# A change to a kernel

A Trainium2 kernel in raw Bass. Each change is traced through the code before it is run; then its result is given, and at the end why.

## The inputs

From the reference program:

~~~python
D_MODEL = 1024
BATCH = 1
SEQ = 256
DEPTH = 2
N_META = 16
N_MIXERS = 2
N_A_LAYERS = (DEPTH + 1) // 2
N_B_LAYERS = DEPTH // 2
DA_HEADS = 8
DA_HEAD_DIM = D_MODEL // (2 * DA_HEADS)
DA_V_DIM = 2 * DA_HEAD_DIM
Q_BLOCK = 128
SUBLN_EPS = 1e-5
RW_HEAD_DIM = 64
RW_HEADS = D_MODEL // RW_HEAD_DIM
RW_DECAY_LORA = 64
RW_AAA_LORA = 64
RW_GATE_LORA = 160
RW_N_MIX = 6
RW_LNX_EPS = 64e-5
D_FF = 2816
N_EXPERTS = 8
TOP_K = 2
D_FF_EXPERT = 3584
LN_EPS = 1e-5
DEEPNORM_ALPHA = (2.0 * DEPTH) ** 0.25
DEEPNORM_BETA = (8.0 * DEPTH) ** -0.25
N_HEADS = 8
HEAD_DIM = 128
ATTN_WIDTH = N_HEADS * HEAD_DIM
IDX_HEADS = 16
IDX_DIM = 64
TOPK_MAX = 256
D_RNN = 1408
RNN_BLOCKS = 16
RNN_BLOCK_DIM = D_RNN // RNN_BLOCKS
CONV_WIDTH = 4
LRU_C = 8.0
ROPE_THETA = 10000.0
NORM_EPS = 1e-6
SPLIT_SIZES = (ATTN_WIDTH, ATTN_WIDTH, ATTN_WIDTH, ATTN_WIDTH,
               IDX_HEADS * IDX_DIM, IDX_DIM, IDX_HEADS,
               D_RNN, D_RNN, D_MODEL, D_MODEL)
N_IN = sum(SPLIT_SIZES)
def setup_inputs(seed=0):
    out = dict(first_inputs(seed))
    for name, value in second_inputs(seed + 1).items():
        if name != "x":
            out[name + "_2"] = value
    return out
def setup_inputs(seed=0):
    import zlib
    import numpy as np
    out = dict(_drawn_inputs(seed))
    spreads = {}
    factors = {'attn_lam_q1': 3.078,
     'attn_lam_k2': 6.847,
     'attn_subln_g': 3.672,
     'rw_a0': 3.207,
     'rw_k_k': 4.384,
     'rw_lnx_g': 4.879,
     'rw_lnx_b': 3.946,
     'moe_b_router': 3.097,
     'norm_g_2': 3.511,
     'conv_b_2': 3.013,
     'b_rg_2': 8.0,
     'b_ig_2': 8.0,
     'final_g_2': 2.776}
    for name, (base, spread) in spreads.items():
        noise = np.random.default_rng([zlib.crc32(name.encode()), seed]).standard_normal(out[name].shape)
        drawn = base * np.exp(spread * noise) if base else spread * noise
        out[name] = __import__('jax').numpy.asarray(drawn.astype(out[name].dtype))
    for name, factor in factors.items():
        out[name] = (out[name] * factor).astype(out[name].dtype)
    return out
~~~

## The kernel

This version passes the check below. Parts that the changes do not touch are left out, as marked.

~~~python
import concourse.bass as bass
from concourse import mybir
from collections import Counter
import numpy as np
F32 = mybir.dt.float32
I32 = mybir.dt.int32
F32R = mybir.dt.float32r
ALU = mybir.AluOpType
ACT = mybir.ActivationFunctionType
AX = mybir.AxisListType.X
MUL, ADD, SUB, MAX = ALU.mult, ALU.add, ALU.subtract, ALU.max
D = 1024
KC = 8
NMETA = 16
SEQ = 256
T = NMETA + SEQ
ALPHA = 4.0 ** 0.25
QT = [(0, 96), (96, 96), (192, 80)]
CH = 55
# ... lines 20 to 26 stand in the diff
NEG = -1.0e30
TAKEN = -3.0e38
FFN = 2816
FE = 3584
NE = 8
RB = 88
# ... lines 33 to 47 left out
SIGNALS = {event: name for name, events in {
# ... lines 49 to 60 left out
    "route": "by_expert logits top_logit odds mk count flag ht ht_hi rank rows",
    "route_mm": "by_expert_mm logits_mm ht_mm count_mm rank_mm rows_mm",
    "b": "iq ik iwt plus plus_exp plus_log xr xr_zero q k iw conv rot spun scored log_a roots_in lru_out rnn_in mb gr ga ma bv lru "
         "index decays roots",
    "b_mm": "rot_mm index_mm lru_mm iw_mm b_scores_mm b_turned_mm b_o_mm",
    "b_attn": "b_max b_exps b_shares b_scores b_turned b_o o_hi o_lo b_top hc_hi hc_lo rnn ma_gate",
# ... lines 67 to 74 stand in the diff
        self.count, self.passed, self.last, self.side = Counter(), {}, None, ""
        self.piece = Counter()
    def sig(self, event, *key, sem=None, by=1):
        s = sem or f"{SIGNALS.get(event, event)}{self.side}_{self.name}"
        self.count[s] += by
        self.last = self.counted[(event, *key)] = (s, self.count[s])
        return self.sem(s), by
    def own(self):
        return self.sig("order", self.name, self.side, self.count[f"order{self.side}_{self.name}"])
    def also(self, event, *key):
        self.counted[(event, *key)] = self.last
    def wait_ge(self, token):
        if token is None or self.passed.get(token[0], 0) >= token[1]:
            return
        self.passed[token[0]] = token[1]
        self.e.wait_ge(self.sem(token[0]), token[1])
    def at(self, event, *key):
        if not self.known:
            return None
        return self.known[(event, *key)]
class Stream:
    def __init__(self, name, slots, parts, after=None):
        self.name, self.slots, self.parts, self.after = name, slots, parts, after
        self.loads, self.pieces, self.of = [], [], {}
# ... lines 99 to 113 left out
        before = m - len(self.slots)
# ... lines 115 to 119 left out
def bc(a, shape, axis):
    return a.unsqueeze(axis).to_broadcast(shape)
# ... lines 122 to 127 left out
def build(nc, A, out, known=None, stages=99):
    sems, counted = {}, {}
    def sem(name):
# ... lines 131 to 133 left out
    top = [-(-nc.sbuf_base // 32) * 32]
    END = 229368
    def at_offset(name, offset, cols, dt=F32):
        assert offset + 4 * cols <= END, (name, offset + 4 * cols, END)
        return nc.alloc_sbuf_tensor_at(name, [128, cols], dt, offset=offset)[:, :]
    def tile(name, cols, dt=F32):
        o = top[0]
        top[0] += -(-cols // 8) * 32
        return at_offset(name, o, cols, dt)
    def tile3(name, a, b, dt=F32):
        return tile(name, a * b, dt).rearrange("p (a b) -> p a b", a=a)
# ... lines 145 to 147 left out
    H = tile3("H", KC, T)
    flag = tile("flag", 1, I32)
    RAW_AT = top[0]
    RAW = [tile(f"raw{i}", 2048) for i in range(NRAW)]
    PARTS_AT = top[0]
# ... lines 153 to 158 stand in the diff
    one_of_8 = CB[:, 576:591]
    by_head = CB[:, 448:576].rearrange("p (f h) -> p f h", f=KC)
    def par(name, i=0, n=1, p=128):
# ... lines 162 to 168 left out
        before, holder[b] = holder.get(b), (event, *key)
# ... lines 170 to 208 left out
    for f0 in range(0, FFN // 128, 2):
# ... lines 210 to 222 left out
    def load(sp, st):
# ... lines 224 to 227 left out
        for view, src in st.loads[m][0]:
            sp.e.dma_start(view(st.slot(m)), src).then_inc(
                *sp.sig("raw", st.name, m, sem=f"raw_{st.name}{m % len(st.slots)}", by=16))
    def high(act, st):
# ... lines 232 to 240 left out
        act.e.activation(st.two(n)[0], st.raw(n), ACT.Copy).then_inc(*act.sig("hi", st.name, n, sem=f"hi_{st.name}"))
# ... lines 242 to 256 left out
    def project_unit(pe, st, event, i, m, X, Tn, x_event=None, b=None):
        n, (wh, wl) = piece(pe, st)
        b, before = bank(event, i, b=b)
# ... lines 260 to 267 left out
    def unsplit_units(pe, st, event, units, X, Tn, x_event=None):
# ... lines 269 to 288 left out
    def project_units(pe, st, event, items, X, Tn, x_event, banks=None):
        taken = []
        for j, (event, i) in enumerate(items):
            b, before = bank(event, i, b=banks[j] if banks else None)
            taken.append((event, i, b, before, *piece(pe, st)))
        for event, i, b, before, n, w in taken:
            if before:
                pe.wait_ge(pe.at(*before))
        def row(k, b, w):
            return mm3(pe.e, PS[:, b, 0:Tn], w[0][:, k, :], w[1][:, k, :], X[0][:, k, :], X[1][:, k, :], k == 0, k == KC - 1)
# ... lines 299 to 303 left out
        for event, i, b, before, n, w in taken:
# ... lines 305 to 310 left out
    def contract_pe(pe, st, event, nf, X, Tn, x_event=None, banks=None, layer=None):
# ... lines 312 to 336 left out
    def ps(event, *key, p=128, n=T):
        return PS[0:p, bank_of[(event, *key)], 0:n]
    top[0] = ARENA
    LNQ, LNR, LNS = tile3("ln_sq", KC, T), tile("ln_r", T), tile("ln_s", T)
    def busy_pe(pe, n, *key, at=None):
        b, before = bank("busy", *key, b=at)
# ... lines 343 to 347 left out
    def norm_pe(pe, key, after, Tn=T):
        b, before = bank("ln_sum", key)
# ... lines 350 to 355 left out
        b, before = bank("ln_var", key)
# ... lines 357 to 407 left out
    def split_act(act, event, x, hi, ev=None):
# ... lines 409 to 419 left out
    top[0] = ARENA
# ... lines 421 to 423 left out
    NP_ = 4
# ... lines 425 to 449 left out
    def attention_pe(pe):
# ... lines 451 to 468 left out
        def scores(n):
            h, i = ITEMS[n]
            q0, qn = QT[i]
# ... lines 472 to 480 left out
        def turned(n):
            h, i = ITEMS[n]
            q0, qn = QT[i]
# ... lines 484 to 520 left out
    def attention_act(act):
# ... lines 522 to 545 left out
        def exps(n):
            h, i = ITEMS[n]
            qn, s = QT[i][1], n % NP_
            act.wait_ge(act.at("row_max", n))
            for c in range(2):
                t = e.activation(at_e[s][0:qn, c, :], at_s[s][0:qn, c, :], ACT.Exp, bias=at_x[s][0:qn, 2 + c:3 + c],
                                 scale=0.125, accum_out=at_x[s][0:qn, 4 + c:5 + c])
            t.then_inc(*act.sig("exps", n))
        def turned(n):
            h, i = ITEMS[n]
            q0, qn = QT[i]
# ... lines 557 to 590 left out
    def attention_dve(dve):
# ... lines 592 to 616 left out
        def first(n):
            h, i = ITEMS[n]
            q0, qn = QT[i]
# ... lines 620 to 633 left out
        def second(n):
            h, i = ITEMS[n]
            qn, s = QT[i][1], n % NP_
# ... lines 637 to 684 left out
    top[0] = ARENA + 4 * (KC * T + 2 * T + 32)
# ... lines 686 to 691 left out
        for f0 in range(2, FFN // 128, 2):
# ... lines 693 to 700 left out
        for f0 in range(0, FFN // 128, 2):
# ... lines 702 to 717 left out
        for f0 in range(0, FFN // 128, 2):
# ... lines 719 to 736 left out
    top[0] = ARENA
# ... lines 738 to 748 left out
    def u_at(n):
        return ARENA + n * (-(-KC * TS // 8) * 32)
# ... lines 751 to 753 left out
    MIXED = {2: of_u("mix2", 11), 3: of_u("mix3", 4), 4: of_u("mix4", 5), 5: of_u("mix5", 0)}
# ... lines 755 to 765 left out
    def scan_tile(name, cols, at=None):
# ... lines 767 to 771 left out
    def heads3(name, n, at=None):
# ... lines 773 to 783 left out
        for x, (to, nm) in enumerate(((AKP, "akp"), (ARP, "arp"), (ABQ, "abq"))):
# ... lines 785 to 788 left out
    WAVES = [range(0, 4), range(4, 8), range(8, 10)]
# ... lines 790 to 842 left out
    def rwkv_pe(pe):
# ... lines 844 to 908 left out
        def take(event, *key, b=None):
            b, before = bank(event, *key, b=b)
            pe.wait_ge(pe.at(*before))
            return b
# ... lines 913 to 924 left out
        def forward(w):
            gs = WAVES[w]
# ... lines 927 to 934 left out
        def back(w):
            gs = WAVES[w]
# ... lines 937 to 1093 left out
    def rwkv_act(act):
# ... lines 1095 to 1126 left out
        for d in range(2):
# ... lines 1128 to 1131 left out
            for f in range(KC):
                e.activation(rw_a[d][:, f, 0:T], rw_a[d][:, f, 0:T], ACT.Identity, bias=less_ka[:, f:f + 1],
                             scale=par("k_a", f)).then_inc(*act.sig("k_part", d, f))
# ... lines 1135 to 1182 left out
        none = lambda *x: 0
# ... lines 1184 to 1214 left out
    def rwkv_dve(dve):
        e = dve.e
        def mix(i, k):
            X = MIXED[i][:, k, :]
# ... lines 1219 to 1342 left out
        def pre(g):
            d, ci = groups[g]
            for nm, dst, mk in (("akp", AKP, f"strict{d}"), ("arp", ARP, f"incl{d}"), ("abq", ABQ, f"neg{d}")):
# ... lines 1346 to 1350 left out
                e.tensor_tensor(dst[g % 2], ps56(nm, g), mask(mk), MUL).then_inc(*dve.sig(nm, g))
# ... lines 1352 to 1360 left out
        def grow(g):
# ... lines 1362 to 1365 left out
            e.tensor_tensor(sm[d], sm[d], bc(fac[d][:, :, ci if d == 0 else ci - 1], [128, KC, 64], 2), MUL).then_inc(
                *dve.sig("state", g + 2))
        none = lambda *x: 0
# ... lines 1369 to 1392 left out
        def y_low(f):
            dve.wait_ge(dve.at("x_hi", "rw_o", f))
            e.tensor_tensor(po_y[1][:, f, :], y[:, f, :], po_y[0][:, f, :].bitcast(F32), SUB).then_inc(*dve.sig("x_lo", "rw_o", f))
# ... lines 1396 to 1412 left out
    def rwkv_pool(pool):
# ... lines 1414 to 1420 left out
        e.tensor_tensor(bonus, bonus, bc(par("r_k", 0, 8), [128, KC, TS], 2), MUL).then_inc(*pool.sig("bonus"))
# ... lines 1422 to 1424 left out
    mcst = at_offset("c_moe", u_at(10) + 4 * 8192, 224)
# ... lines 1426 to 1428 left out
    CS_AT = u_at(3) - 16 * SEQ
    cs = [(at_offset(f"cos{i}", CS_AT + 8 * i * SEQ, SEQ), at_offset(f"sin{i}", CS_AT + (8 * i + 4) * SEQ, SEQ)) for i in range(2)]
    tri, iota_r, iota_p = mcst[:, 0:96], mcst[:, 96:96 + CAP], mcst[:, 192:193]
    top[0] = u_at(14)
    gt, rt = tile("gt", T), tile("rt", T)
    sc = [tile(f"sc{i}", 64) for i in range(3)]
# ... lines 1435 to 1452 stand in the diff
    top[0] = MOE_AT
    dh = tile3("dh", NF, T)
    dt_, ds_ = tile("dt", T), tile("ds", T)
    GB = at_offset("GB", u_at(0), KC * T).rearrange("p (a b) -> p a b", a=KC)
    def four_rows(slot):
        return slot.rearrange("p (k n) -> p k n", k=4)
    for e_ in range(NE):
# ... lines 1460 to 1468 left out
    def load_moe(sp):
# ... lines 1470 to 1475 left out
        if m >= len(SM.slots):
            sp.wait_ge(sp.at("used", "M", 2 * (m - len(SM.slots)) + 1))
        sp.e.dma_start(SM.slot(m), SM.loads[m][0][0][1]).then_inc(*sp.sig("raw", "M", m, sem=f"raw_M{m % len(SM.slots)}", by=16))
    def moe_load(pe, m):
        pe.wait_ge(pe.at("raw", "M", m))
        return four_rows(SM.slot(m))
    def moe_used(pe, m):
        return pe.sig("used", "M", 2 * m + 1, sem="used_M", by=2)
# ... lines 1484 to 1494 stand in the diff
        x.passed, x.side = seen, ""
    def rows_pe(pe, what, e_, src):
        b, before = bank(what, pe.side, e_)
        if before:
            pe.wait_ge(pe.at(*before))
        pe.wait_ge(pe.at("rows", 2, 1))
        pe.e.matmul(PS[:, b, 0:T], ident[0:NE, e_:e_ + 1].to_broadcast([NE, 128]), src[0:NE, :], start=True,
                    stop=True).then_inc(*pe.sig("row_mm", pe.side, what, e_))
    def moe_pe(pe):
# ... lines 1504 to 1507 left out
        b, before = bank("by_expert")
# ... lines 1509 to 1514 left out
        for i, (q0, qn) in enumerate(QT):
# ... lines 1516 to 1528 left out
        b, before = bank("count")
        pe.wait_ge(pe.at(*before))
        for i, (q0, qn) in enumerate(QT):
            pe.wait_ge(pe.at("mk", i))
# ... lines 1533 to 1535 left out
        for i, (q0, qn) in enumerate(QT):
# ... lines 1537 to 1543 left out
        for i, (q0, qn) in enumerate(QT):
            for x, src in enumerate((rk[i], sc[i][:, 56:64])):
# ... lines 1546 to 1548 left out
                e.transpose(PS[0:NE, b, 0:qn], src[0:qn], ident[0:qn, 0:qn]).then_inc(*pe.sig("rows_mm", i, x))
# ... lines 1550 to 1558 left out
    def dense_pe(pe):
        e = pe.e
        for e_ in range(NE):
            rows_pe(pe, "gate_row", e_, gt)
        for e_ in range(NE):
            for g, j in ((g, j) for g in range(NG) for j in range(2)):
                ms = [SM.of["in", e_, g, j, k] for k in range(2)]
                ws = [moe_load(pe, m) for m in ms]
                for x in range(4):
# ... lines 1568 to 1574 left out
                    t.then_inc(*(moe_used(pe, ms[1]) if x == 3 else pe.sig("dense_mm", e_, 4 * g + x, j)))
                pe.also("dense_mm", e_, 4 * g + 3, j)
            for half in range(2):
                bs = [bank("dense_out", e_, 4 * half + j) for j in range(4)]
                for f in range(NF):
                    m = SM.of["out", e_, half, f // 4]
                    w = moe_load(pe, m)[:, f % 4, :]
                    pe.wait_ge(pe.at("dense_in", e_, f, 1))
# ... lines 1583 to 1586 left out
                                     stop=f == NF - 1)
                    if f % 4 == 3:
                        t.then_inc(*moe_used(pe, m))
# ... lines 1590 to 1603 stand in the diff
        dve.wait_ge(dve.last)
        for e_ in range(NE):
            if e_:
                dve.wait_ge(dve.at("dense_out_mm", e_ - 1, KC - 1))
            for f in range(NF):
                dve.wait_ge(dve.at("dense_mm", e_, f, 1))
                dve.wait_ge(dve.at("dense_in", e_, f, 0))
                e.tensor_tensor(dh[:, f, :], dt_, ps("dense_in", e_, f, 1), MUL).then_inc(*dve.sig("dense_in", e_, f, 1))
            for i in range(KC):
                dve.wait_ge(dve.at("dense_out_mm", e_, i))
                x = acc[:, i, :] if e_ == 0 else ds_
                dve.wait_ge(dve.last)
                e.tensor_tensor(x, GB[:, e_, :], ps("dense_out", e_, i), MUL).then_inc(
                    *dve.sig("dense_out", e_, i))
                if e_:
                    dve.wait_ge(dve.last)
                    e.tensor_tensor(acc[:, i, :], acc[:, i, :], ds_, ADD).then_inc(*dve.own())
        dve.wait_ge(dve.last)
    def sparse_pe(pe):
        e = pe.e
        def take(event, *key):
            b, before = bank(event, *key)
            pe.wait_ge(pe.at(*before))
            return b
        def picked(e_):
            pe.wait_ge(pe.at("picks"))
            pe.wait_ge(pe.at("ht_zero"))
            pe.wait_ge(pe.at("ht", 2, 1))
            for hf in range(2):
                b = take("picked", e_, hf)
# ... lines 1634 to 1645 stand in the diff
                                    ident[0:CAP, 0:CAP])
                t.then_inc(*pe.sig("xe_mm", e_, hf))
        def scatter(e_):
            pe.wait_ge(pe.at("rank_row", "s", e_))
            for f in range(KC):
# ... lines 1651 to 1658 stand in the diff
            for f in range(4):
                t = e.transpose(PS[:, b, f * CAP:(f + 1) * CAP], hid[g % 2][0:CAP, f * 128:(f + 1) * 128],
                                ident[0:CAP, 0:CAP])
# ... lines 1662 to 1672 stand in the diff
            for g in range(NG):
                for what in ("gate", "up"):
                    pe.wait_ge(pe.at("x_lo", "xe", e_, 1))
                    b = take(what, "s", e_, g)
                    for k1 in range(0, KC, 2):
                        n, (wh, wl) = piece(pe, SM)
                        for k in range(2):
                            t = mm3(e, PS[0:CAP, b, :], xh[:, k1 + k, :], xl[:, k1 + k, :], wh[:, k, :], wl[:, k, :],
                                    k1 + k == 0, k1 + k == KC - 1)
                        t.then_inc(*used(pe, SM, n))
# ... lines 1683 to 1690 stand in the diff
                    n, (wh, wl) = piece(pe, SM)
                    pe.wait_ge(pe.at("mh", e_, f1 // 4))
                    for f in (f1, f1 + 1):
                        t = mm3(e, PS[0:CAP, b, :], mh[0][:, f, :], mh[1][:, f, :], wh[:, f - f1, :], wl[:, f - f1, :],
                                f == 0, f == NF - 1)
# ... lines 1696 to 1705 stand in the diff
        e = act.e
# ... lines 1707 to 1714 stand in the diff
            xh, xl = xe[e_ % 2]
            for hf in range(2):
                act.wait_ge(act.at("xe_mm", e_, hf))
                if e_ >= 2:
                    act.wait_ge(act.at("up.mm", "s", e_ - 2, NG - 1))
                e.activation(flat(xh[:, 4 * hf:4 * hf + 4, :]), ps("xe", e_, hf, n=4 * CAP), ACT.Copy).then_inc(
                    *act.sig("x_hi", "xe", e_, hf))
        def turned(e_, g):
            act.wait_ge(act.at("mh_mm", e_, g))
            if e_:
# ... lines 1725 to 1743 stand in the diff
                    turned(e_, g - 1)
                act.wait_ge(act.at("gate.mm", "s", e_, g))
                if g >= 2:
                    act.wait_ge(act.at("mh_mm", e_, g - 2))
                elif e_:
                    act.wait_ge(act.at("mh_mm", e_ - 1, NG - 1 if g % 2 == (NG - 1) % 2 else NG - 2))
                e.activation(hid[g % 2][0:CAP], ps("gate", "s", e_, g, p=CAP, n=512), ACT.Silu).then_inc(
                    *act.sig("gate", "s", e_, g))
                for n in range(4):
                    high(act, SM)
            for hf in range(2):
                for f1 in range(0, NF, 2):
# ... lines 1756 to 1773 stand in the diff
                o = slice(4 * hf, 4 * hf + 4)
                dve.wait_ge(dve.at("x_hi", "xe", e_, hf))
                e.tensor_tensor(flat(xl[:, o, :]), ps("xe", e_, hf, n=4 * CAP), flat(xh[:, o, :]).bitcast(F32), SUB).then_inc(
                    *dve.sig("x_lo", "xe", e_, hf))
                dve.also("xe", e_, hf)
# ... lines 1779 to 1811 stand in the diff
                for n in range(4):
                    low(dve, SM)
                if g:
                    turned(e_, g - 1)
                for n in range(4):
                    low(dve, SM)
                h = hid[g % 2][0:CAP]
# ... lines 1819 to 1845 stand in the diff
            x = sc[i][0:qn]
            act.wait_ge(act.at("top_logit", i))
            e.activation(x[:, 24:32], x[:, 0:8], ACT.Exp, bias=x[:, 16:17], accum_out=x[:, 17:18]).then_inc(*act.sig("odds", i))
        act.wait_ge(act.at("ht_zero"))
        for i, (q0, qn) in enumerate(QT):
            for hf in range(2):
                act.wait_ge(act.at("ht_mm", i, hf))
                e.activation(Ht[0][0:qn, i, hf * 512:(hf + 1) * 512], ps("ht", i, hf, p=qn, n=512), ACT.Copy).then_inc(
                    *act.sig("ht_hi", i, hf))
        act.wait_ge(act.at("rows", 2, 1))
# ... lines 1856 to 1859 left out
    def moe_dve(dve):
        e = dve.e
        X = [sc[i][0:qn] for i, (q0, qn) in enumerate(QT)]
        b = bank_of["logits",]
        own = [None] * 3
        for i in range(3):
            e.memset(rk[i], 0.0).then_inc(*dve.own())
        dve.wait_ge(dve.at("by_expert_mm"))
        e.tensor_copy(gt[0:NE], ps("by_expert", p=NE)).then_inc(*dve.sig("by_expert"))
        dve.wait_ge(dve.at("logits_mm"))
        dve.wait_ge(dve.last)
        for i, x in enumerate(X):
            e.tensor_tensor(x[:, 0:8], PS[0:QT[i][1], b, i * NE:(i + 1) * NE], par("b_router", 0, 8, QT[i][1]), ADD).then_inc(
# ... lines 1873 to 1903 left out
        for i, x in enumerate(X):
            dve.wait_ge(own[i])
            e.tensor_scalar(x[:, 40:48], x[:, 48:56], -1.0, None, ALU.is_equal).then_inc(*dve.sig("mk", i))
# ... lines 1907 to 1910 left out
        for i, x in enumerate(X):
            dve.wait_ge(own[i])
            dve.wait_ge(dve.at("mk", i))
# ... lines 1914 to 1919 left out
        e.tensor_copy(cn[:, 0:8], ps("count", n=8)).then_inc(*dve.sig("count"))
        dve.wait_ge(dve.last)
        e.tensor_reduce(cn[:, 8:9], cn[:, 0:8], AX, MAX).then_inc(*dve.own())
        dve.wait_ge(dve.last)
        e.tensor_scalar(flag, cn[:, 8:9], CAP + 0.5, None, ALU.is_gt).then_inc(*dve.sig("flag"))
        for i, (q0, qn) in enumerate(QT):
            for hf in range(2):
                c = slice(hf * 512, (hf + 1) * 512)
                dve.wait_ge(dve.at("ht_hi", i, hf))
                e.tensor_tensor(Ht[1][0:qn, i, c], ps("ht", i, hf, p=qn, n=512), Ht[0][0:qn, i, c].bitcast(F32), SUB).then_inc(
                    *dve.sig("ht", i, hf))
        for i, (q0, qn) in enumerate(QT):
# ... lines 1932 to 1934 left out
        for i, (q0, qn) in enumerate(QT):
            for x, dst in enumerate((rt, gt)):
                dve.wait_ge(dve.at("rows_mm", i, x))
                e.tensor_copy(dst[0:NE, q0:q0 + qn], ps("rows", i, x, p=NE, n=qn)).then_inc(*dve.sig("rows", i, x))
# ... lines 1939 to 1946 left out
    top[0] = ARENA
# ... lines 1948 to 1961 left out
    top[0] = B_AT = u_at(3)
# ... lines 1963 to 1972 left out
    top[0] = M1_AT
# ... lines 1974 to 1976 left out
    top[0] = XR_AT + NRB * (SEQ + 3) * 4
# ... lines 1978 to 1991 left out
    for n, f in ((n, f) for n in range(NRB) for f in range(NRC)):
        f0, f1 = max(n * RB, f * 128), min((n + 1) * RB, (f + 1) * 128)
# ... lines 1994 to 2004 left out
    top[0] = B_AT
# ... lines 2006 to 2071 left out
        b, before = bank("rms_sum", l)
# ... lines 2073 to 2104 left out
    def projected(pe, l, what, i, X=None, x_event=None, m=128, b=None):
        project_unit(pe, SB, what, (l, i), m, X or (hh, hl), SEQ, x_event, b)
    def psb(what, l, i, p=128):
        return ps(what, (l, i), p=p, n=SEQ)
    def second_pe(pe, l):
# ... lines 2110 to 2126 left out
        b, before = bank("iw", l)
# ... lines 2128 to 2134 left out
        def rotate(name, x, i, f0, n=2):
# ... lines 2136 to 2141 left out
        def index(i, h):
            nk, p0 = 128 * (i + 1), 64 * (h % 2)
            b, before = bank("index", l, i, h)
            pe.wait_ge(pe.at(*before))
            pe.wait_ge(pe.at("rot", l, "ik", 0))
            e.matmul(PS[:, b, 0:nk], iq[p0:p0 + 64, h // 2, i * 128:(i + 1) * 128], ik[p0:p0 + 64, 0, 0:nk], start=True,
                     stop=True).then_inc(*pe.sig("index_mm", l, i, h))
# ... lines 2149 to 2247 left out
    def second_act(act, l):
# ... lines 2249 to 2262 left out
        e0, ab, u1, mk_, ln = [spv[:, i, :] for i in range(5)]
# ... lines 2264 to 2274 left out
        def index(i, h):
            nk = 128 * (i + 1)
            act.wait_ge(act.at("index_mm", l, i, h))
            if i or h >= 2:
                act.wait_ge(act.at("scored", l, *divmod(16 * i + h - 2, 16)))
            elif h == 0:
                act.wait_ge(act.at("iw", l))
            e.activation(rel[h % 2][:, 0:nk], ps("index", l, i, h, n=nk), ACT.Relu).then_inc(*act.sig("index", l, i, h))
# ... lines 2283 to 2383 left out
    def second_dve(dve, l):
# ... lines 2385 to 2394 left out
        e0, ab, u1, mk_, ln, nsp_ = [spv[:, i, :] for i in range(6)]
# ... lines 2396 to 2436 left out
        def rotate(name, x, i, f0, n=2):
# ... lines 2438 to 2448 left out
        def index(i, h):
            nk = 128 * (i + 1)
            o, x = score[:, i, 0:nk], rel[h % 2][:, 0:nk]
            dve.wait_ge(dve.at("index", l, i, h))
            dve.wait_ge(dve.last)
            if h == 0:
                e.tensor_scalar(o, x, iw[:, i, h:h + 1], None, MUL).then_inc(*dve.sig("scored", l, i, h))
            else:
                e.scalar_tensor_tensor(o, x, iw[:, i, h:h + 1], o, MUL, ADD).then_inc(*dve.sig("scored", l, i, h))
# ... lines 2458 to 2498 left out
        def top(p):
# ... lines 2500 to 2617 left out
    def second_pool(pool, l):
        e = pool.e
        for n in range(NRB):
            for p, q_, f in BY_HEAD[n]:
                pool.wait_ge(pool.at("conv", l, f))
                e.dma_start(CX[p, n, :], C1[q_, f, :]).then_inc(*pool.sig("heads", l, by=16))
        for n in range(NRB):
            pool.wait_ge(pool.at("lru_out", l, n // 2))
            for p, q_, f in BY_HEAD[n]:
                e.dma_start(HC[q_, f, :], CX[p, n, :]).then_inc(*pool.sig("hc", l, by=16))
# ... lines 2628 to 2633 left out
    def m_low(pool, l, i):
        pool.wait_ge(pool.at("m_hi", l, i))
        pool.wait_ge(pool.at("m_sum", l, i))
        pool.e.tensor_tensor(k_r[:, i, :], M[:, i, :], q_r[:, i, :].bitcast(F32), SUB).then_inc(*pool.sig("m_lo", l, i))
    def sync(sp):
        e = sp.e
        for c in range(4):
            e.dma_start(flat(H[:, 2 * c:2 * c + 2, :]), A["hT"][:, 2 * c * T:(2 * c + 2) * T]).then_inc(
                *sp.sig("h_in", c, by=16, sem=f"h_in{c}"))
# ... lines 2643 to 2645 left out
        e.dma_start(PAR, A["par"]).then_inc(*sp.sig("consts", by=16))
        e.dma_start(CB, A["c_base"]).then_inc(*sp.sig("consts", by=16))
        load(sp, SQ)
        e.dma_start(flat(dist), A["c_dist"]).then_inc(*sp.sig("dist", by=16))
# ... lines 2650 to 2653 left out
        if stages < 3:
# ... lines 2655 to 2657 left out
            e.dma_start(out, H).then_inc(*sp.sig("out_dma", by=16))
            sp.wait_ge(sp.last)
            return
        while sp.piece["A"] < SA.of["rv", 0] + NRAW:
            load(sp, SA)
        sp.wait_ge(sp.at("h", 1, KC - 1))
# ... lines 2664 to 2669 stand in the diff
        if stages > 3:
            sp.wait_ge(sp.at("scan_mm", "y", len(groups) - 1))
            e.dma_start(turns.bitcast(I32), A["pos"]).then_inc(*sp.sig("c_moe", by=16))
            e.dma_start(mcst, A["c_moe"]).then_inc(*sp.sig("c_moe", by=16))
# ... lines 2674 to 2677 left out
        if stages == 3:
            sp.wait_ge(sp.at("h", 2, KC - 1))
            e.dma_start(out, H).then_inc(*sp.sig("out_dma", by=16))
# ... lines 2681 to 2684 left out
        if stages == 4:
            sp.wait_ge(sp.at("h", 3, KC - 1))
            e.dma_start(out, H).then_inc(*sp.sig("out_dma", by=16))
# ... lines 2688 to 2694 left out
        e.dma_start(bcst, A["c_b2"]).then_inc(*sp.sig("c_b2", by=16))
        while sp.piece["B"] < (len(SB.loads) if stages > 6 else SB.of[("iq", 1), 0] + NRAW):
            load(sp, SB)
        if stages < 8:
            sp.wait_ge(sp.at("out", (stages - 6, KC - 1)))
            e.dma_start(out, H).then_inc(*sp.sig("out_dma", by=16))
        else:
# ... lines 2702 to 2714 stand in the diff
        x = Engine(name, e, sem, known, counted)
        for f in stage_list(name):
            f(x)
# ... lines 2718 to 2730 left out
    def _(e):
        sync(Engine("sp", e, sem, known, counted))
    block.__exit__(None, None, None)
    return counted
def constants():
# ... lines 2736 to 2746 left out
    for i, (q0, qn) in enumerate(QT):
# ... lines 2748 to 2755 left out
    at = (np.arange(128)[:, None] % 4 == np.arange(4)[None, :]).astype(f)
# ... lines 2757 to 2764 left out
    for x in range(2):
        qp = x * 128 + np.arange(128)
        b2[:, 256 + x * 256:512 + x * 256] = np.where(np.arange(SEQ)[None, :] <= qp[:, None], 0.0, NEG)
    moe = np.zeros((128, 224), f)
# ... lines 2769 to 2774 stand in the diff
        moe[:, 193 + x] = inv[np.arange(128) % half]
    return {"c_moe": moe, "c_b2": b2, "c_base": base, "c_dist": dist.reshape(128, 3 * T), "c_rw": rw}
def by_partition(v, p=128):
    return np.ascontiguousarray(v.reshape(-1, p).T)
def expert_tiles(g):
    w = np.stack([g["moe_w_gate"][0], g["moe_w_up"][0]], 1).reshape(NE, 2, 2, 4, 128, FE // 512, 512)
# ... lines 2781 to 2826 left out
~~~

## The check

Each version is built for the chip and then run in the instruction-level simulator with its race detector on. The run must end, and the outputs must be finite and agree with the reference within bounds. A version can fail by a data race, a semaphore race, a deadlock, NaN or inf, wrong values, a read of memory that it has not written, or a refusal by the build. The simulator fills memory that was never written with NaN and refuses most reads of bytes that still belong to an earlier tile.

## Change 1, to the kernel above

~~~diff
--- before.py
+++ after.py
@@ -20,7 +20,7 @@
 NCH = 5
 TS = 276
 NRAW = 3
-PICK_AT = 0, 26
+MERGE_AT = (0, 8), (0, 16)
 GATHER_AT = 1, 4
 NPART = 4
 CAP = 96
@@ -67,8 +67,8 @@
     "b_out": "out_a out m_sum m_hi m_lo",
     "rms": "rms_sum rms_sq rms_root hn",
     "tables": "angles sines",
-    "moe": "picks picked xe gate_row rank_row scattered mh mh_hi y_hi y_lo slots dense_in dense_out",
-    "moe_mm": "row_mm picked_mm xe_mm scattered_mm mh_mm slots_mm dense_mm dense_out_mm"}.items() for event in events.split()}
+    "moe": "at_rows to_rows go_rows h_rows parted summed merged picks picked xe gate_row rank_row scattered mh mh_hi y_hi y_lo slots dense_in dense_out",
+    "moe_mm": "merged_mm row_mm picked_mm xe_mm scattered_mm mh_mm slots_mm dense_mm dense_out_mm"}.items() for event in events.split()}
 class Engine:
     def __init__(self, name, e, sem, known, counted):
         self.name, self.e, self.sem, self.known, self.counted = name, e, sem, known, counted
@@ -153,6 +153,9 @@
     PARTS = [(tile(f"wh{i}", D, F32R), tile(f"wl{i}", D, F32R)) for i in range(NPART)]
     ARENA = top[0]
     PS = nc.alloc_psum_tensor("PS", [128, 8, 512], F32)
+    X_ROWS, Y_ROWS = [nc.dram_tensor(n, (rows, D), F32, kind="Internal").ap()
+                      for n, rows in (("x_rows", (NE - 1) * CAP + T + 16), ("y_rows", (NE - 1) * CAP))]
+    zeros = at_offset("zeros", 228640, 128)
     ident = CB[:, 0:128]
     ones = CB[:, 128:256]
     blk = CB[:, 256:384]
@@ -1435,18 +1438,28 @@
     mk = [x[:, 40:48] for x in sc]
     rk = [tile(f"rk{i}", 8) for i in range(3)]
     cn, gs = tile("cn", 9), tile("gs", NE)
+    Y_AT = top[0]
     Yh, Yl = tile("Yh", D, F32R), tile("Yl", D, F32R)
+    Y = [at_offset(f"y_out{n}", Y_AT + n * 4 * D, D) for n in range(2)]
     xe = [two("xe0", KC, CAP)]
     top[0] = u_at(3)
     acc = tile3("acc", KC, T)
     MOE_AT = top[0]
     Ht = two("Ht", 3, D)
-    P1 = tile("P1", 3 * NE * CAP, F32R).rearrange("p (i e r) -> p i e r", i=3, e=NE)
+    YR = [at_offset(f"y_row{n}", MOE_AT + n * 12288, 3 * D).rearrange("p (a b) -> p a b", a=3) for n in range(2)]
+    HR_AT = top[0]
+    HR = tile3("h_row", 3, D)
+    END_X = {0: 0, NE - 1: 1}
+    P1 = tile("P1", 3 * 2 * CAP, F32R).rearrange("p (i e r) -> p i e r", i=3, e=2)
     hid = [tile(f"hid{n}", 512) for n in range(2)]
     G = tile("G", D)
-    PG = [tile(f"PG{n}", T, F32R) for n in range(2)]
+    PG = tile("PG", T, F32R)
+    rt_ = [tile(f"route{i}", 40) for i in range(3)]
+    put_at = [tile(f"put_at{i}", 2, I32) for i in range(3)]
+    take_at = [tile(f"take_at{i}", 2, I32) for i in range(3)]
+    assert top[0] <= u_at(10)
+    top[0] = HR_AT
     xe.append(two("xe1", KC, CAP))
-    assert top[0] <= u_at(10)
     top[0] = u_at(0)
     mh = two("mh", NF, CAP)
     assert top[0] <= CS_AT
@@ -1484,11 +1497,14 @@
     def sides(x, dense, sparse):
         x.wait_ge(x.at("flag"))
         f = x.e.value_load(flag[0:1, 0:1])
-        seen, loads = dict(x.passed), x.count["used_M"]
+        shared = ("used_M", "at_rows", "go_rows")
+        seen, before = dict(x.passed), {s: x.count[s] for s in shared}
         with x.e.If(f != 0):
             x.side = "d"
             dense(x)
-        x.passed, x.count["used_M"] = dict(seen), loads
+        x.passed = dict(seen)
+        for s in shared:
+            x.count[s] = before[s]
         with x.e.Else():
             x.side = "s"
             sparse(x)
@@ -1590,14 +1606,21 @@
                 for j in range(4):
                     pe.also("dense_out_mm", e_, 4 * half + j)
     def dense_act(act):
+        act.wait_ge(act.at("to_rows", 2, 1))
         for e_ in range(NE):
             for f in range(NF):
                 act.wait_ge(act.at("dense_mm", e_, f, 0))
                 if e_ or f:
                     act.wait_ge(act.at("dense_in", *((e_, f - 1) if f else (e_ - 1, NF - 1)), 1))
                 act.e.activation(dt_, ps("dense_in", e_, f, 0), ACT.Silu).then_inc(*act.sig("dense_in", e_, f, 0))
+        act.wait_ge(act.at("dense_out", NE - 1, KC - 1))
+        act.wait_ge(act.last)
+        act.e.activation(dt_[:, 0:1], dt_[:, 0:1], ACT.Copy).then_inc(*act.sig("go_rows", sem="go_rows"))
+        act.wait_ge(act.at("from_rows", 2, 1))
     def dense_dve(dve):
         e = dve.e
+        route_rows(dve)
+        dve.wait_ge(dve.at("to_rows", 2, 1))
         for e_ in range(NE):
             dve.wait_ge(dve.at("row_mm", "d", "gate_row", e_))
             e.tensor_copy(GB[:, e_, :], ps("gate_row", "d", e_)).then_inc(*dve.sig("gate_row", "d", e_))
@@ -1634,12 +1657,11 @@
                 c = slice(hf * 512, (hf + 1) * 512)
                 for i in range(3):
                     for x in range(2):
-                        t = e.matmul(PS[0:CAP, b, :], P1[:, i, e_, :], Ht[x][:, i, c], start=i + x == 0, stop=i + x == 3)
+                        t = e.matmul(PS[0:CAP, b, :], P1[:, i, 0, :], Ht[x][:, i, c], start=i + x == 0, stop=i + x == 3)
                 t.then_inc(*pe.sig("picked_mm", e_, hf))
-            rows_pe(pe, "rank_row", e_, rt)
         def gathered(e_):
             for hf in range(2):
-                pe.wait_ge(pe.at("picked", e_, hf))
+                pe.wait_ge(pe.at("picked", e_, hf) if e_ == 0 else pe.at("g_rows", e_))
                 b = take("xe", e_, hf)
                 for f in range(4):
                     t = e.transpose(PS[:, b, f * CAP:(f + 1) * CAP], G[0:CAP, (4 * hf + f) * 128:(4 * hf + f + 1) * 128],
@@ -1651,8 +1673,15 @@
                 pe.wait_ge(pe.at("y_lo", e_, f // 4))
                 b = take("scattered", e_, f)
                 c = slice(f * 128, (f + 1) * 128)
-                e.matmul(PS[:, b, 0:T], Yh[:, c], PG[e_ % 2], start=True, stop=False)
-                e.matmul(PS[:, b, 0:T], Yl[:, c], PG[e_ % 2], start=False, stop=True).then_inc(*pe.sig("scattered_mm", e_, f))
+                e.matmul(PS[:, b, 0:T], Yh[:, c], PG, start=True, stop=False)
+                e.matmul(PS[:, b, 0:T], Yl[:, c], PG, start=False, stop=True).then_inc(*pe.sig("scattered_mm", e_, f))
+        def merged(f0):
+            pe.wait_ge(pe.at("summed", 2))
+            for f in range(f0, f0 + 4):
+                b = take("merged", f)
+                for i, (q0, qn) in enumerate(QT):
+                    t = e.transpose(PS[:, b, q0:q0 + qn], YR[0][0:qn, i, f * 128:(f + 1) * 128], ident[0:qn, 0:qn])
+                t.then_inc(*pe.sig("merged_mm", f))
         def turned(e_, g):
             pe.wait_ge(pe.at("up", "s", e_, g))
             b = take("mh", e_, g)
@@ -1662,11 +1691,11 @@
             t.then_inc(*pe.sig("mh_mm", e_, g))
         picked(0)
         b = take("slots")
-        for x in range(NE):
-            for i, (q0, qn) in enumerate(QT):
-                t = e.matmul(PS[0:CAP, b, x:x + 1], P1[0:qn, i, x, :].bitcast(F32), sc[i][0:qn, 56 + x:57 + x], start=i == 0,
-                             stop=i == 2)
+        for i, (q0, qn) in enumerate(QT):
+            t = e.matmul(PS[0:CAP, b, 0:1], P1[0:qn, i, 1, :].bitcast(F32), sc[i][0:qn, 55 + NE:56 + NE], start=i == 0,
+                         stop=i == 2)
         t.then_inc(*pe.sig("slots_mm"))
+        rows_pe(pe, "rank_row", NE - 1, rt)
         gathered(0)
         for e_ in range(NE):
             xh, xl = xe[e_ % 2]
@@ -1683,8 +1712,6 @@
                     pe.also(what + ".mm", "s", e_, g)
                     if what == "gate" and g:
                         turned(e_, g - 1)
-                if g == 0 and e_:
-                    scatter(e_ - 1)
             for hf in range(2):
                 b = take("y_moe", e_, hf)
                 for f1 in range(0, NF, 2):
@@ -1696,10 +1723,10 @@
                     t.then_inc(*used(pe, SM, n))
                     if hf == 0 and f1 == 2:
                         turned(e_, NG - 1)
-                    if e_ + 1 < NE and (hf, f1) == PICK_AT:
-                        picked(e_ + 1)
                     if e_ + 1 < NE and (hf, f1) == GATHER_AT:
                         gathered(e_ + 1)
+                    if e_ + 1 == NE and (hf, f1) in MERGE_AT:
+                        merged(4 * MERGE_AT.index((hf, f1)))
                 pe.also("y_moe.mm", e_, hf)
         scatter(NE - 1)
     def sparse_act(act):
@@ -1707,8 +1734,6 @@
         def picked(e_):
             for hf in range(2):
                 act.wait_ge(act.at("picked_mm", e_, hf))
-                if e_:
-                    act.wait_ge(act.at("xe_mm", e_ - 1, hf))
                 e.activation(G[0:CAP, hf * 512:(hf + 1) * 512], PS[0:CAP, bank_of["picked", e_, hf], :], ACT.Copy).then_inc(
                     *act.sig("picked", e_, hf))
         def gathered(e_):
@@ -1725,19 +1750,47 @@
                 act.wait_ge(act.at("y_moe.mm", e_ - 1, 1))
             e.activation(flat(mh[0][:, 4 * g:4 * g + 4, :]), ps("mh", e_, g, n=4 * CAP), ACT.Copy).then_inc(
                 *act.sig("mh_hi", e_, g))
+        def rows_in(e_):
+            act.wait_ge(act.at("to_rows", 2, 1))
+            act.wait_ge(act.at("xe_mm", e_ - 1, 1))
+            e.dma_start(G[0:CAP], X_ROWS[e_ * CAP:(e_ + 1) * CAP, :]).then_inc(*act.sig("g_rows", e_, sem="g_rows", by=16))
         def row(e_, hf):
+            c = slice(hf * 512, (hf + 1) * 512)
             act.wait_ge(act.at("y_moe.mm", e_, hf))
+            if e_ < NE - 1:
+                if e_ >= 2:
+                    act.wait_ge(act.at("y_stored", e_ - 2))
+                e.activation(Y[e_ % 2][0:CAP, c], ps("y_moe", e_, hf, p=CAP, n=512), ACT.Copy).then_inc(
+                    *act.sig("y_moe", e_, hf))
+                if hf:
+                    act.wait_ge(act.last)
+                    e.dma_start(Y_ROWS[e_ * CAP:(e_ + 1) * CAP, :], Y[e_ % 2][0:CAP]).then_inc(
+                        *act.sig("y_stored", e_, sem="y_stored", by=16))
+                return
             act.wait_ge(act.at("slots"))
-            if e_:
-                act.wait_ge(act.at("scattered_mm", e_ - 1, KC - 1))
-            e.activation(Yh[0:CAP, hf * 512:(hf + 1) * 512], ps("y_moe", e_, hf, p=CAP, n=512), ACT.Copy,
-                         scale=gs[0:CAP, e_:e_ + 1]).then_inc(*act.sig("y_hi", e_, hf))
+            e.activation(Yh[0:CAP, c], ps("y_moe", e_, hf, p=CAP, n=512), ACT.Copy, scale=gs[0:CAP, 0:1]).then_inc(
+                *act.sig("y_hi", e_, hf))
+        def rows_out():
+            act.wait_ge(act.at("y_stored", NE - 2))
+            e.activation(rt_[0][:, 39:40], iota_p, ACT.Copy).then_inc(*act.sig("go_rows", sem="go_rows"))
+        def parted():
+            for i, (q0, qn) in enumerate(QT):
+                act.wait_ge(act.at("from_rows", i, 1))
+                act.wait_ge(act.at("at_rows", 2))
+                e.activation(YR[0][0:qn, i, :], YR[0][0:qn, i, :], ACT.Copy, scale=rt_[i][0:qn, 34:35]).then_inc(
+                    *act.sig("parted", i))
         for n in range(NPART):
             high(act, SM)
         picked(0)
         gathered(0)
         for e_ in range(NE):
             for g in range(NG):
+                if e_ + 1 < NE and g == 5:
+                    rows_in(e_ + 1)
+                if e_ + 1 == NE and g == 1:
+                    rows_out()
+                if e_ + 1 == NE and g == 4:
+                    parted()
                 for n in range(4):
                     high(act, SM)
                 if g:
@@ -1756,18 +1809,23 @@
                     high(act, SM)
                     if hf == 0 and f1 == 2:
                         turned(e_, NG - 1)
-                    if e_ + 1 < NE and (hf, f1) == PICK_AT:
-                        picked(e_ + 1)
                     if e_ + 1 < NE and (hf, f1) == GATHER_AT:
                         gathered(e_ + 1)
                 row(e_, hf)
     def sparse_dve(dve):
         e = dve.e
-        def picked(e_):
+        def ranked(e_):
             dve.wait_ge(dve.at("row_mm", "s", "rank_row", e_))
-            if e_ >= 2:
-                dve.wait_ge(dve.at("scattered_mm", e_ - 2, KC - 1))
-            e.tensor_scalar(PG[e_ % 2], ps("rank_row", "s", e_), iota_p, None, ALU.is_equal).then_inc(*dve.sig("rank_row", "s", e_))
+            e.tensor_scalar(PG, ps("rank_row", "s", e_), iota_p, None, ALU.is_equal).then_inc(*dve.sig("rank_row", "s", e_))
+        def summed():
+            for i, (q0, qn) in enumerate(QT):
+                dve.wait_ge(dve.at("parted", i))
+                e.scalar_tensor_tensor(YR[0][0:qn, i, :], YR[1][0:qn, i, :], rt_[i][0:qn, 35:36], YR[0][0:qn, i, :], MUL,
+                                       ADD).then_inc(*dve.sig("summed", i))
+        def merged(f0):
+            for f in range(f0, f0 + 4):
+                dve.wait_ge(dve.at("merged_mm", f))
+                e.tensor_copy(acc[:, f, :], ps("merged", f)).then_inc(*dve.sig("merged", f))
         def gathered(e_):
             xh, xl = xe[e_ % 2]
             for hf in range(2):
@@ -1779,33 +1837,32 @@
         def row(e_, hf):
             c = slice(hf * 512, (hf + 1) * 512)
             dve.wait_ge(dve.at("y_hi", e_, hf))
-            e.scalar_tensor_tensor(Yl[0:CAP, c], ps("y_moe", e_, hf, p=CAP, n=512), gs[0:CAP, e_:e_ + 1],
+            e.scalar_tensor_tensor(Yl[0:CAP, c], ps("y_moe", e_, hf, p=CAP, n=512), gs[0:CAP, 0:1],
                                    Yh[0:CAP, c].bitcast(F32), MUL, SUB).then_inc(*dve.sig("y_lo", e_, hf))
             dve.also("y_moe", e_, hf)
         def scatter(e_):
             for f in range(KC):
                 dve.wait_ge(dve.at("scattered_mm", e_, f))
-                if e_ == 0:
-                    e.tensor_copy(acc[:, f, :], ps("scattered", e_, f)).then_inc(*dve.sig("scattered", e_, f))
-                else:
-                    dve.wait_ge(dve.at("scattered", e_ - 1, f))
-                    e.tensor_tensor(acc[:, f, :], acc[:, f, :], ps("scattered", e_, f), ADD).then_inc(
-                        *dve.sig("scattered", e_, f))
+                dve.wait_ge(dve.at("merged", f))
+                e.tensor_tensor(acc[:, f, :], acc[:, f, :], ps("scattered", e_, f), ADD).then_inc(
+                    *dve.sig("scattered", e_, f))
         def turned(e_, g):
             o = slice(4 * g, 4 * g + 4)
             dve.wait_ge(dve.at("mh_hi", e_, g))
             e.tensor_tensor(flat(mh[1][:, o, :]), ps("mh", e_, g, n=4 * CAP), flat(mh[0][:, o, :]).bitcast(F32), SUB).then_inc(
                 *dve.sig("mh", e_, g))
         for i in range(3):
-            t = e.tensor_tensor(P1[:, i], bc(iota_r, [128, NE, CAP], 1), bc(rk[i], [128, NE, CAP], 2), ALU.is_equal)
+            for x, n in END_X.items():
+                t = e.tensor_scalar(P1[:, i, n, :], iota_r, rk[i][:, x:x + 1], None, ALU.is_equal)
         t.then_inc(*dve.sig("picks"))
         e.memset(Yh[CAP:128].bitcast(F32), 0.0)
         e.memset(Yl[CAP:128].bitcast(F32), 0.0)
-        picked(0)
         for n in range(NPART):
             low(dve, SM)
         dve.wait_ge(dve.at("slots_mm"))
-        e.tensor_copy(gs[0:CAP], ps("slots", p=CAP, n=NE)).then_inc(*dve.sig("slots"))
+        e.tensor_copy(gs[0:CAP, 0:1], ps("slots", p=CAP, n=1)).then_inc(*dve.sig("slots"))
+        ranked(NE - 1)
+        dve.wait_ge(dve.at("zeroed"))
         gathered(0)
         for e_ in range(NE):
             for g in range(NG):
@@ -1819,27 +1876,79 @@
                 dve.wait_ge(dve.at("gate", "s", e_, g))
                 dve.wait_ge(dve.at("up.mm", "s", e_, g))
                 e.tensor_tensor(h, h, ps("up", "s", e_, g, p=CAP, n=512), MUL).then_inc(*dve.sig("up", "s", e_, g))
-                if g == 0 and e_:
-                    scatter(e_ - 1)
+                if e_ == 0 and g == 0:
+                    route_rows(dve)
+                if e_ + 1 == NE and g == 5:
+                    summed()
             for hf in range(2):
                 for f1 in range(0, NF, 2):
                     low(dve, SM)
                     if hf == 0 and f1 == 2:
                         turned(e_, NG - 1)
-                    if e_ + 1 < NE and (hf, f1) == PICK_AT:
-                        picked(e_ + 1)
                     if e_ + 1 < NE and (hf, f1) == GATHER_AT:
                         gathered(e_ + 1)
-                row(e_, hf)
+                    if e_ + 1 == NE and (hf, f1) in MERGE_AT:
+                        merged(4 * MERGE_AT.index((hf, f1)))
+                if e_ + 1 == NE:
+                    row(e_, hf)
         scatter(NE - 1)
         dve.wait_ge(dve.last)
+    def route_rows(dve):
+        e = dve.e
+        X = [(i, rt_[i][0:qn], sc[i][0:qn], qn) for i, (q0, qn) in enumerate(QT)]
+        ab = [x[:, 32:34] for i, x, s, qn in X]
+        for i, x, s, qn in X:
+            e.tensor_tensor(x[:, 0:8], mcst[0:qn, 200:208], mk[i][0:qn], MUL).then_inc(*dve.own())
+        dve.wait_ge(dve.last)
+        for i, x, s, qn in X:
+            e.tensor_tensor(x[:, 0:8], x[:, 0:8], rk[i][0:qn], ADD).then_inc(*dve.own())
+        dve.wait_ge(dve.last)
+        for i, x, s, qn in X:
+            e.tensor_reduce(x[:, 32:33], x[:, 0:8], AX, MAX)
+            e.tensor_reduce(x[:, 36:37], x[:, 0:8], AX, ADD).then_inc(*dve.own())
+        dve.wait_ge(dve.last)
+        for i, x, s, qn in X:
+            e.tensor_tensor(x[:, 33:34], x[:, 36:37], x[:, 32:33], SUB).then_inc(*dve.own())
+        dve.wait_ge(dve.last)
+        for i, x, s, qn in X:
+            e.tensor_scalar(put_at[i][0:qn], ab[i], -1.0, None, ADD)
+            e.scalar_tensor_tensor(x[:, 37:39], ab[i], (NE - 1) * CAP + 0.5, ab[i], ALU.is_lt, MUL)
+            for n in range(2):
+                t = e.scalar_tensor_tensor(x[:, 8 + 8 * n:16 + 8 * n], x[:, 0:8], ab[i][:, n:n + 1], s[:, 56:64], ALU.is_equal, MUL)
+            t.then_inc(*dve.own())
+        dve.wait_ge(dve.last)
+        for i, x, s, qn in X:
+            for n in range(2):
+                e.tensor_reduce(x[:, 34 + n:35 + n], x[:, 8 + 8 * n:16 + 8 * n], AX, ADD)
+            e.tensor_scalar(take_at[i][0:qn], x[:, 37:39], -1.0, 0.0, ADD, MAX)
+            e.tensor_scalar(x[:, 24:26], x[:, 37:39], 0.5, None, ALU.is_gt).then_inc(*dve.own())
+        dve.wait_ge(dve.last)
+        for i, x, s, qn in X:
+            e.tensor_tensor(x[:, 34:36], x[:, 34:36], x[:, 24:26], MUL).then_inc(*dve.sig("at_rows", i, sem="at_rows"))
     def moe_pool(pool):
         pool.wait_ge(pool.at("h", 2, KC - 1))
         for x in range(2):
             t = pool.e.memset(Ht[x][64:128].bitcast(F32), 0.0)
         t.then_inc(*pool.sig("ht_zero"))
+        pool.wait_ge(pool.at("ht", 2, 1))
+        for i, (q0, qn) in enumerate(QT):
+            pool.e.tensor_tensor(HR[0:qn, i, :], Ht[0][0:qn, i, :].bitcast(F32), Ht[1][0:qn, i, :].bitcast(F32), ADD).then_inc(
+                *pool.sig("h_rows", i))
+        pool.wait_ge(pool.at("zeroed"))
+        pool.wait_ge(pool.at("at_rows", 2))
+        for i, (q0, qn) in enumerate(QT):
+            for n in range(2):
+                pool.wait_ge(pool.at("h_rows", i))
+                pool.e.indirect_dma_start(X_ROWS, bass.IndirectOffsetOnAxis(put_at[i][0:qn, n:n + 1].bitcast(mybir.dt.uint32), 0),
+                                          HR[0:qn, i, :], None).then_inc(*pool.sig("to_rows", i, n, sem="to_rows", by=16))
         if stages > 4:
             tables_pool(pool)
+        pool.wait_ge(pool.at("go_rows"))
+        for i, (q0, qn) in enumerate(QT):
+            for n in range(2):
+                pool.e.indirect_dma_start(YR[n][0:qn, i, :], None, Y_ROWS,
+                                          bass.IndirectOffsetOnAxis(take_at[i][0:qn, n:n + 1].bitcast(mybir.dt.uint32), 0)).then_inc(
+                    *pool.sig("from_rows", i, n, sem="from_rows", by=16))
     def moe_act(act):
         e = act.e
         for i, (q0, qn) in enumerate(QT):
@@ -2664,6 +2773,9 @@
         e.dma_start(cst, A["c_rw"]).then_inc(*sp.sig("c_rw", by=16))
         while sp.piece["A"] < SA.of["g2"]:
             load(sp, SA)
+        sp.wait_ge(sp.at("zeros"))
+        e.dma_start(X_ROWS[CAP:NE * CAP, :].rearrange("(p q) (a b) -> p (q a) b", p=CAP, b=128),
+                    bc(zeros[0:CAP], [CAP, 56, 128], 1)).then_inc(*sp.sig("zeroed", by=16))
         sp.wait_ge(sp.at("scan_mm", "y", len(groups) - 1))
         for m in range(NRAW):
             load(sp, SA)
@@ -2702,13 +2814,15 @@
             sp.wait_ge(sp.at("hn", 2, KC - 1))
             e.dma_start(out, OUT).then_inc(*sp.sig("out_dma", by=16))
         sp.wait_ge(sp.last)
+    def zeros_pool(pool):
+        pool.e.memset(zeros, 0.0).then_inc(*pool.sig("zeros"))
     block = nc.Block().__enter__()
     def stage_list(name):
         none = lambda x: 0
         lists = {"pe": [attention_pe, ffn_pe, rwkv_pe, moe_pe, none, second_pe],
                  "act": [attention_act, ffn_act, rwkv_act, moe_act, none, second_act],
                  "dve": [attention_dve, ffn_dve, rwkv_dve, moe_dve, none, second_dve],
-                 "pool": [none, none, rwkv_pool, moe_pool, none, second_pool]}[name]
+                 "pool": [zeros_pool, none, rwkv_pool, moe_pool, none, second_pool]}[name]
         f = lists.pop()
         return (lists + [lambda x: f(x, 0), lambda x: f(x, 1)])[:stages]
     def run(name, e):
@@ -2769,6 +2883,7 @@
     moe[0:96, 0:96] = np.arange(96)[:, None] < np.arange(96)[None, :]
     moe[:, 96:192] = 1 + np.arange(96)
     moe[:, 192] = 1 + np.arange(128)
+    moe[:, 200:208] = CAP * np.arange(NE)
     for x, half in enumerate((64, 32)):
         dim = 2 * half
         inv = np.float32(10000.0) ** (-np.arange(0, dim, 2, dtype=f) / np.float32(dim))
~~~

### Trace

1. The hunks, in order.
 - Constants: `PICK_AT` goes and `MERGE_AT` comes in.
 - SIGNALS: new events, all under "moe" or "moe_mm".
 - DRAM `x_rows` (672+272+16 = 960 rows) and `y_rows` (672 rows); `zeros` at 228640, 128 columns.
 - Tiles: `Y` over Yh/Yl, `YR` at MOE_AT, `HR`, P1 cut to two experts, a single `PG`, `rt_`, `put_at`, `take_at`; xe1 laid over HR_AT.
 - `sides`: restores three shared counts.
 - Dense side: ACT and DVE take part in the row handshakes.
 - Sparse side: experts 0 and 7 use matmul; experts 1 to 6 use DRAM rows; merged rows replace the scatter.
 - `route_rows`, Pool indirect DMAs, SP zero fill, `zeros_pool`, `moe[:, 200:208]`.

2. Space. `zeros` ends at 228640+512 = 229152, below END 229368. Whether another tile reaches 228640 is not printed, because most offsets are left out. Y0 is 4096 bytes at Y_AT, which is Yh, and Y1 is Yl. YR[0] spans MOE_AT to +12288 and YR[1] the next 12288. Ht is two F32R tiles of 3*1024 columns, 12288 bytes each if `two` allocates them in sequence, so YR covers Ht exactly and ends at HR_AT. HR is 12288 bytes. xe1 holds 2*8*96*4 = 6144 bytes from HR_AT, inside HR.

3. Column use in mcst: 224 columns; 192 is iota_p, 193 and 194 are inv, and 200:208 is new. The c_moe rows therefore carry CAP*e for every partition.

4. Rank meaning. P1 compares `iota_r` (1..96) with rk, so rk is 1-based and 0 when unpicked. `route_rows` gives x[0:8] = 96*e*mk + rk, so a chosen expert's value is 96e+rank. `ab` is the max and the sum minus the max, which is the second chosen expert. `put_at` = ab−1, so expert e's rank 1 goes to row 96e. `take_at` is the same clipped at 0, with rows of expert 7 (ab ≥ 673) masked by `is_lt 672.5`. Expert 0 does use Y_ROWS rows 0..95: `row` stores for e_ < 7, including 0. Is rk possibly nonzero for unpicked entries? iota matching needs zeros there in the old code too. With top-2 distinct, ab0 > ab1 > 0. On overflow the last row is 672+272 = 944, below 960.

5. Same-engine hazards inside `route_rows`. The reduce into 32 and the reduce into 36 both read the earlier stage, and only the second increments. In the next stage x[:,33] reads 32 and 36 after `dve.last`; DVE is strict FIFO and the increment fires on completion, so the earlier reduce is covered. Stage 5 writes put_at, 37:39 and 8:24 from ab and closes with one increment. Stage 6 reduces 8:16 and 16:24 into 34 and 35; `take_at` reads 37:39, and 24:26 is written from 37:39. Column 24:26 does not overlap 8:24. The final multiply writes 34:36 under at_rows. `at_rows`,2 counts three increments. put_at is read by Pool after at_rows 2, later than its writes.

6. Inputs: `mk` is sc[:,40:48], written in moe_dve before and still needed; s[:,56:64] is the gate. rk is ready before ranking. In the sparse order `route_rows` starts after picks, on DVE itself.

7. X_ROWS. The zero fill writes CAP..NE*CAP = rows 96..768, 672 rows = 96*7; the rearranged view "(p q)(a b) -> p (q a) b" with q=7, a=8 gives 56, which matches `bc(zeros,[96,56,128],1)`. The slowest dimension, 96, matches on both sides. Grouping (q a) needs stride q = 1024 = 8*128, so it merges. Pool waits `zeroed` before the scatter. ACT reads X_ROWS rows 96..671 after `to_rows`,2,1. That semaphore counts six DMAs of 16 to 96, and the wait on the last token is the total 96, so all have landed.

8. Scatter destinations: each token's n=0 and n=1 rows are unique per (expert, rank), so no two DMAs share a row while ranks stay ≤ CAP. On overflow 96e+rank can name another expert's row, and the six indirect DMAs are in flight together with no wait between them. That path sets flag and runs dense, where X_ROWS goes unread. Two unordered writes to one DRAM row would still be a race if an expert held over 96 of 272 tokens. The average is 544/8 = 68. Does the check's input overflow? `moe_b_router` is scaled by 3.097, and the data are not printed, so this stays a possibility. Even without value overlap, a tool treating indirect destinations as the whole tensor would see six unordered writes; the Trainium skill does not say how that is judged.

9. HR. Pool adds Ht[0] + Ht[1], both full partitions 0:qn, after ht 2,1, and writes HR. Ht is later overwritten by YR through Pool gathers. The gather waits `go_rows`. The last readers of Ht are PE picked(0) and Pool's adds. ACT's go_rows comes in expert 7 after `y_stored`,6, which needs y_moe.mm 6, so picked(0) long precedes it. The adds precede to_rows, which ACT waited for.

10. xe1 over HR: written by ACT `gathered(1)` high. ACT's `rows_in(1)` waited `to_rows`,2,1, so HR has been read. DVE writes xl only after x_hi. That closes the overlay. HR's own write: what stood at HR_AT earlier? Pool's adds follow ht 2,1 in time, and the old P1 stood there, written by DVE after similar stages; the earlier occupants of the u_at(3)..u_at(10) region are rwkv tiles finished before h 2,7.

11. rt_ and put_at first writes: DVE in route_rows, while these lie before u_at(10), the same rwkv region. mcst sits above u_at(10). CS_AT to u_at(3) holds the cos and sin tables, apart from MOE. In the dense side, `dh` is at MOE_AT and covers 28*272*4 = 30464 bytes (NF = 3584/128 = 28), from MOE_AT over Ht (24576) and into HR. DVE dense waits `to_rows`,2,1 before writing dh, so HR is read. dt_ and ds_ follow dh: at MOE_AT+30464 to 32640, inside HR, which ends at 36864. So rt_ and put_at beyond HR stay clear. ACT writes dt_ after its own to_rows wait.

12. Dense gather: Pool overwrites YR (dh) after go_rows, which ACT raises after dense_out 7,7. By then PE's last dh reads precede dense_out, and DVE's last `ds_` write may follow, but ds_ is outside YR. `go_rows` there writes dt_[:,0:1] in place; its readers finished. The gather reads Y_ROWS, a DRAM tensor never written on the dense side; its fill would be NaN and the result is not consumed, but a read of unwritten DRAM would count only if dense runs. take_at is in rows 0..671; an overflowing index stays in bounds.

13. Shared counters. `at_rows` rises by 3 on both sides, `go_rows` by 1 on both. `to_rows`/`from_rows` are Pool's outside the If. `known[("at_rows",2)]` and go_rows tokens are the same either way. `y_stored`, `g_rows` belong to sparse only and have no side suffix because `sem` is given; only sparse uses them. `passed` after sides is `seen`, so nothing is skipped wrongly.

14. Y reuse. Y0 and Y1 alias Yh and Yl. DVE memsets partitions 96:128 of these at the start, while Y uses 0:96. In expert 7, Yh (the Y0 bytes) is written by ACT `row(7,0)`: the DMA of expert 6 used Y0 and `rows_out` waits `y_stored`,6. y_stored is a single semaphore for all the stores: the wait for e_−2 is value 16*(e_−1). At e_=2 ACT waits y_stored ≥ 16 with expert 1's DMA possibly also issued and adding to the same semaphore. The Trainium skill's DMA page says precisely that two DMAs in flight sharing one semaphore let the lower wait pass early.

15. Is DMA 1 ordered after DMA 0 by anything else? `row(1,1)` waits y_moe.mm 1 and `act.last`, then issues; no wait on y_stored,0 lies there, since `if e_ >= 2` guards it. At e_=2, `wait_ge(y_stored,0)` has value 16. DMA 1 was issued by ACT before that wait, on the same queue. A wait that different increments can meet is the definition of a semaphore race. Both DMAs share the ACT queue, but the skill says completion is not FIFO per issuing engine. If the detector credits same-queue order, or if DMA 0's long completion does not count, it would close. Compare the passing code: `raw_{slot}` uses one semaphore per slot, while `consts` and `c_moe` share one but are waited by the total, and Pool's `heads` likewise takes its last token.

16. The other shared ones. `g_rows`: rows_in(e_) waits xe_mm e_−1, which needs g_rows e_−1 on PE for e_ ≥ 2, so one is in flight. `from_rows`: parted waits `from_rows`,i,1 for i = 0, which is value 32, while all six DMAs from Pool are issued back to back; values 32, 64 and 96 can be met by mixed increments. This is certain on every schedule: no wait separates them. It lies on the sparse path that normal routing takes.

17. Weighing. The arithmetic, overlays and handshakes close. Partial waits on `from_rows` do not: a semaphore reached by different in-flight DMAs. `y_stored`,0 is met first, at expert 2. A DRAM race in step 8 needs overflow. The forecast is a semaphore race, with some chance that queue order is credited.

Verdict before the run: it fails with a semaphore race (chance of passing: 30 in 100).

### Result

The version failed with a semaphore race.

~~~text
SemaphoreRace: Activation (I-35179) waits for semaphore $211 from_rows >= 32, which can be met by Pool (I-36865) (incremented it to 16), Pool (I-36868) (incremented it to 32) and also by Pool (I-36877) (incremented it to 80), Pool (I-36880) (incremented it to 96): on hardware the wait may pass after either.
~~~

## Why change 1 failed

Another version passed the same check. Against the failing version (the hunks that bear on the fault; 3 others are left out):

~~~diff
--- before.py
+++ after.py
@@ -1616,7 +1616,8 @@
         act.wait_ge(act.at("dense_out", NE - 1, KC - 1))
         act.wait_ge(act.last)
         act.e.activation(dt_[:, 0:1], dt_[:, 0:1], ACT.Copy).then_inc(*act.sig("go_rows", sem="go_rows"))
-        act.wait_ge(act.at("from_rows", 2, 1))
+        for i in range(3):
+            act.wait_ge(act.at("from_rows", i, 1))
     def dense_dve(dve):
         e = dve.e
         route_rows(dve)
@@ -1765,13 +1767,14 @@
                 if hf:
                     act.wait_ge(act.last)
                     e.dma_start(Y_ROWS[e_ * CAP:(e_ + 1) * CAP, :], Y[e_ % 2][0:CAP]).then_inc(
-                        *act.sig("y_stored", e_, sem="y_stored", by=16))
+                        *act.sig("y_stored", e_, sem=f"y_stored{e_ % 2}", by=16))
                 return
             act.wait_ge(act.at("slots"))
             e.activation(Yh[0:CAP, c], ps("y_moe", e_, hf, p=CAP, n=512), ACT.Copy, scale=gs[0:CAP, 0:1]).then_inc(
                 *act.sig("y_hi", e_, hf))
         def rows_out():
-            act.wait_ge(act.at("y_stored", NE - 2))
+            for x in (NE - 3, NE - 2):
+                act.wait_ge(act.at("y_stored", x))
             e.activation(rt_[0][:, 39:40], iota_p, ACT.Copy).then_inc(*act.sig("go_rows", sem="go_rows"))
         def parted():
             for i, (q0, qn) in enumerate(QT):
@@ -1948,7 +1951,7 @@
             for n in range(2):
                 pool.e.indirect_dma_start(YR[n][0:qn, i, :], None, Y_ROWS,
                                           bass.IndirectOffsetOnAxis(take_at[i][0:qn, n:n + 1].bitcast(mybir.dt.uint32), 0)).then_inc(
-                    *pool.sig("from_rows", i, n, sem="from_rows", by=16))
+                    *pool.sig("from_rows", i, n, sem=f"from_rows{i}", by=16))
     def moe_act(act):
         e = act.e
         for i, (q0, qn) in enumerate(QT):
~~~

`rows_out` lets Pool issue six gathers back to back, all with `*pool.sig("from_rows", i, n, sem="from_rows", by=16)`, so their tokens run 16, 32, 48, 64, 80, 96. In `parted`, `act.wait_ge(act.at("from_rows", i, 1))` waits for 32 at `i` = 0 and 64 at `i` = 1, while the later gathers raise the same semaphore. The message names that wait at 32 and the increments to 80 and 96, likely those of `i` = 2 from their values, beside 16 and 32.

The deciding rule is the message's "on hardware the wait may pass after either", and the Trainium skill's DMA page states it too: DMAs in flight that share one semaphore can meet a lower wait before the first has landed.

The repair uses `sem=f"from_rows{i}"`. Each semaphore then counts two gathers, and 32 is its full total. The dense side waits for all three, `for i in range(3):`. This is a cure, because nothing else raises the count.

A chip could be harmed: that page reports stale data read on trn2 in this pattern, and here ACT could scale `YR[0]` before its rows land, with `summed` reading `YR[1]` behind it. No run on a chip is shown here.

The trace in hindsight. The forecast was right, and step 16 decided it: `from_rows` at 32 with six gathers in flight.

False words. Step 16: "values 32, 64 and 96 can be met by mixed increments"; 96 is the full total of six and needs all. Step 1: "experts 0 and 7 use matmul; experts 1 to 6 use DRAM rows"; expert 0's output goes out through `Y_ROWS` and expert 7's input comes in through `X_ROWS`. Step 7: "ACT reads X_ROWS rows 96..671"; `rows_in` runs for experts 1 to 7, so it reads rows 96 to 767. Step 4: "the last row is 672+272 = 944"; `put_at` subtracts 1, so 943. Step 12: "DVE's last `ds_` write may follow"; that write carries the `dense_out` increment ACT waits for, and only the add reading `ds_` follows.

The waits of step 15 for `consts`, `c_moe` and `heads` are left out of the print, but `sig` overwrites `self.counted[(event, *key)]`, so a wait through `at` takes the last token of its key. Step 17's "`y_stored`,0 is met first" holds for ACT's code order, yet the message names `from_rows`. The message reports no `y_stored` wait; the passing version uses `sem=f"y_stored{e_ % 2}"` there. The overflow doubt of step 8 is closed for this run: the wait at 32 stands in `parted`, on the sparse side.

To carry over. When a change issues several DMAs on one semaphore and waits for them in parts, check that every increment a waited value does not count is ordered after that wait or after the increments it counts; where one is ordered after neither, give the DMAs separate semaphores or wait for the total.
